# Latent attention block and gated convolution block with residual layer norms

A Trainium2 kernel in raw Bass, and a series of changes to it. Each change is traced through the code, then its result is given.

Five stages run in turn, each with its own buffers and one instruction stream per engine; most matmul operands are split into high and low F32R halves. Stage B loops over eight head pairs and unrolls a static list of beats: a beat may score one key chunk, take the `Exp` of earlier chunks, transpose ("turn") a finished chunk, multiply it with `v` one beat later, and copy, fold and store a finished unit. Queries, scores and folded outputs share a PSUM ring of five banks, while `ob` accumulates two units in turn. ScalarE writes `Exp` sums to `csum` using the negated maxima that VectorE leaves in `nmax`. Counting semaphores order the engines, some raised ahead with `sem_inc` so that the first waits pass.

## The inputs

The reference program's inputs, by name, type and shape:

~~~text
x: float32 [1, 2048, 1024]
positions: int32 [1, 2048]
meta_tokens: float32 [16, 1024]
ln_g: float32 [2, 1024]
ln_b: float32 [2, 1024]
mla_w_in: float32 [1, 1024, 1696]
mla_q_norm_g: float32 [1, 384]
mla_w_uq: float32 [1, 384, 1536]
mla_kv_norm_g: float32 [1, 256]
mla_w_uk: float32 [1, 256, 1024]
mla_w_uv: float32 [1, 256, 1024]
mla_w_o: float32 [1, 1024, 1024]
conv_w_in: float32 [1, 1024, 4096]
conv_w: float32 [1, 3, 1024]
conv_w_out: float32 [1, 1024, 1024]
~~~

## The kernel

This version passes the check below. Parts that the changes do not touch are left out, as marked.

~~~python
import concourse.bass as bass
import numpy as np
from concourse import mybir
from contextlib import ExitStack
F32 = mybir.dt.float32
F32R = mybir.dt.float32r
I32 = mybir.dt.int32
ALU = mybir.AluOpType
ACT = mybir.ActivationFunctionType
AX = mybir.AxisListType.X
P = 128
D = 1024
KD = D // P
SEQ, META = 2048, 16
T = SEQ + META
PAD = P - META
TP = T + PAD
HEADS, NOPE, ROPE, VH = 16, 64, 32, 64
PAIRS = HEADS // 2
QL, KVL = 384, 256
KQ, KKV = QL // P, KVL // P
DEPTH = 2
ALPHA = float((2 * DEPTH) ** 0.25)
SCALE = float((NOPE + ROPE) ** -0.5)
MASKED = -1e30
RMS_EPS, LN_EPS = 1e-6, 1e-5
CA = 258
NCA = T // CA
MA = KQ + KKV + 1
TURN = float(2 * np.pi)
# ... lines 31 to 33 left out
ROUND = 12582912.0
PI_BELOW = 3.1415925
KCH = [412, 412, 412, 412, 416]
NBLK = T // P
NT = 17
END0 = 2000
LAST0 = 1992
RING = 5
PSLOTS, PSLOTS_OWN = 14, 10
WU = KQ * P
def q_tokens(i):
    return (0, 80) if i == 0 else (T - P, P) if i == NT - 1 else (P * i - 48, P)
def key_chunks(i):
    if i == NT - 1:
        return key_chunks(i - 1) + [(END0, T - END0, [(NBLK, T - LAST0)])]
    n = P * i + 80
    return [(k, min(512, n - k), [(b, min(P, n - b * P)) for b in range(k // P, (min(k + 512, n) + P - 1) // P)])
            for k in range(0, n, 512)]
UNITS = [(0,)] + [(2 * j - 1, 2 * j) for j in range(1, NT // 2 + 1)]
PAIR_UNITS = [(h, u) for u in range(len(UNITS)) for h in range(2)]
TILES = [(h, i, key_chunks(i)) for h, u in PAIR_UNITS for i in UNITS[u]]
TILE_AT = {(h, i): n for n, (h, i, _) in enumerate(TILES)}
FIRST = [sum(len(t[2]) for t in TILES[:n]) for n in range(len(TILES) + 1)]
CHUNKS = FIRST[-1]
# ... lines 58 to 71 left out
def beats():
    beat = [Beat((n, x)) for n, t in enumerate(TILES) for x in range(len(t[2]))]
    start = [FIRST[n] for n in range(len(TILES))] + [CHUNKS]
    at = lambda k: (beat.extend(Beat(None) for _ in range(k + 1 - len(beat))), beat[k])[1]
    exp_at = {}
    for n, t in enumerate(TILES):
        for x in range(len(t[2])):
            k = start[n + 1] + x
            if n + 1 < len(TILES):
                k = min(k, start[n + 2] - 1)
            at(k).exps.append((n, x))
            exp_at[n, x] = k
    for s, (h, u) in enumerate(PAIR_UNITS):
        at(start[max(TILE_AT[h, UNITS[u][0]] - QLEAD, 0)]).queries.append(s)
    turned = [(s, x) for s, (h, u) in enumerate(PAIR_UNITS) for x in range(len(key_chunks(UNITS[u][-1])))]
    ready = []
    for s, x in turned:
        h, u = PAIR_UNITS[s]
        ready.append(READY + max(exp_at[TILE_AT[h, i], x] for i in UNITS[u] if x < len(key_chunks(i))))
    k, n, last = 0, 0, -2
    while n < len(turned):
        waiting = sum(r <= k for r in ready[n:])
        if waiting and (k - last >= 2 or waiting > BACKLOG or k >= CHUNKS):
            at(k).turned = n
            at(k + USED).used = n
            s, x = turned[n]
            if x == len(key_chunks(UNITS[PAIR_UNITS[s][1]][-1])) - 1:
                at(k + USED + 1).copied = s
                f = next(f for f in range(k + USED + 3, CHUNKS + 99) if at(f).folded is None and (f >= CHUNKS or f in start))
                at(f).folded = s
                at(f + 1).stored = s
            n, last = n + 1, k
        k += 1
    return beat, turned
BACKLOG = 3
READY, USED, QLEAD = 1, 1, 3
BEATS, TURNED = beats()
T_ORDER = [(TILE_AT[PAIR_UNITS[s][0], i], x) for s, x in TURNED for i in UNITS[PAIR_UNITS[s][1]] if x < len(key_chunks(i))]
T_NUMBER = {FIRST[n] + x: k for k, (n, x) in enumerate(T_ORDER)}
def t_bank(n):
    _, i, _ = TILES[n]
    return 0 if i == 0 or i % 2 else 1
PADS = {}
for _n, (_h, _i, _chunks) in enumerate(TILES):
    if _i == NT - 1:
        PADS[FIRST[_n + 1] - 1] = (0, END0 - LAST0)
    elif _i % 2 and _i < NT - 2:
        _w = _chunks[-1][1]
        PADS[FIRST[_n + 1] - 1] = (_w, _w + 48)
PAD_ORDER = sorted(PADS)
# ... lines 122 to 130 left out
USES = ring_uses()
BANK = {use: n % RING for n, use in enumerate(USES)}
NKV, NU = 10, len(PAIR_UNITS)
# ... lines 134 to 137 left out
def stage_a(nc, keep, dram):
    cq_hi, cq_lo, ckv_hi, ckv_lo, rot, k_rot, ident = keep
    x_a, w_a, pos, rope_c, gains, ident_d = dram
    with ExitStack() as ctx:
        sb = lambda n, s, d=F32: ctx.enter_context(nc.sbuf_tensor(n, s, d))
        sem = lambda n: ctx.enter_context(nc.semaphore(n))
# ... lines 144 to 155 left out
        banks = ctx.enter_context(nc.psum_tensor("a_banks", [P, 8, 512], F32))
# ... lines 157 to 169 left out
        def _(sp):
            sp.dma_start(g_sb[:, :], gains).then_inc(consts_in, 16)
            sp.dma_start(rc[:, :], rope_c).then_inc(consts_in, 16)
            sp.dma_start(ident[:, :], ident_d).then_inc(consts_in, 16)
            for m in range(MA):
                if m >= 2:
                    sp.wait_ge(w_lo_done, m - 1)
                sp.dma_start(flat(w_st[m % 2]), w_a[m]).then_inc(w_in[m % 2], 16)
                if m == 1:
                    sp.dma_start(x_raw[:, :, :], x_a[0]).then_inc(x_in, 16)
            sp.dma_start(ppos[:, :], pos[:, 0:CA].to_broadcast([P, CA])).then_inc(pos_in, 16)
            with sp.Fori(1, NCA) as c:
                sp.wait_ge(x_split, c + 0)
                sp.dma_start(x_raw[:, :, :], x_a[c]).then_inc(x_in, 16)
                sp.wait_ge(sined, c + 0)
                sp.dma_start(ppos[:, :], pos[:, bass.ds(c * CA, CA)].to_broadcast([P, CA])).then_inc(pos_in, 16)
            sp.wait_ge(consts_in, 48)
        @block.scalar
        def _(act):
            for m in range(MA):
                act.wait_ge(w_in[m % 2], 16 * (m // 2 + 1))
                nc.scalar.activation(w_hi[:, m].rearrange("p k c -> p (k c)"), flat(w_st[m % 2]), ACT.Copy).then_inc(w_hi_done, 1)
            act.wait_ge(w_lo_done, MA)
            with act.Fori(0, NCA) as c:
                cols = bass.ds(c * CA, CA)
                act.wait_ge(angle, c + 1)
                nc.scalar.activation(rot[64:P, cols], ang[64:P, :], ACT.Sin).then_inc(sined, 1)
                for m in range(KQ + KKV):
                    act.wait_ge(proj, c * MA + (m + 1))
                    act.wait_ge(c_split, c * 2 + 2)
                    nc.scalar.activation(craw[:, m, :], banks[:, m, 0:CA], ACT.Copy).then_inc(c_taken, 1)
                act.wait_ge(k_turned, c + 2)
                nc.scalar.activation(ksh[64:96, :], kt[96:P, :], ACT.Copy).then_inc(k_shifted, 1)
                act.wait_ge(k_sum, c + 1)
                nc.scalar.activation(k_rot[96:P, cols], k_rot[64:96, cols], ACT.Copy).then_inc(k_done, 1)
                act.wait_ge(ms_done, c + 1)
                nc.scalar.activation(rt[:, :, :], ms[:, :, :], ACT.Sqrt).then_inc(rooted, 1)
                act.wait_ge(normed, c + 1)
                nc.scalar.activation(cq_hi[:, :, cols], craw[:, 0:KQ, :], ACT.Copy).then_inc(c_hi, 1)
                nc.scalar.activation(ckv_hi[:, :, cols], craw[:, KQ:, :], ACT.Copy).then_inc(c_hi, 1)
        @block.gpsimd
        def _(pool):
            nc.gpsimd.memset(zero[:, :], 0.0).then_inc(zero_set, 1)
            pool.wait_ge(zero_set, 1)
            nc.gpsimd.memset(means[:, 0, :], 1.0 / QL).then_inc(means_set, 1)
            nc.gpsimd.memset(means[:, 1, :], 1.0 / KVL).then_inc(means_set, 1)
            nc.gpsimd.memset(rot[0:64, :], 1.0).then_inc(means_set, 1)
            pool.sem_inc(x_used, 2)
            with pool.Fori(0, NCA // 2) as i:
                for par in range(2):
                    c = i * 2 + par
                    pool.wait_ge(x_in, c * 16 + 16)
                    pool.wait_ge(x_used, c + 1)
                    round_hi(nc, x_hi[:, par], x_raw[:, :, :], zero).then_inc(xh_done, 1)
                    pool.wait_ge(xh_done, c + 1)
                    nc.gpsimd.tensor_tensor(x_lo[:, par], x_raw[:, :, :], x_hi[:, par].bitcast(F32), ALU.subtract).then_inc(x_split, 1)
# ... lines 226 to 253 left out
        def _(dve):
# ... lines 255 to 261 left out
            STEPS = 15
            with dve.Fori(0, NCA) as c:
                cols = bass.ds(c * CA, CA)
                steps = [0]
                def then(ins):
                    steps[0] += 1
                    ins.then_inc(dve_step, 1)
                    dve.wait_ge(dve_step, c * STEPS + steps[0])
# ... lines 270 to 279 left out
                then(nc.vector.tensor_tensor(ang[hp, :], ang[hp, :], turns[hp, :], ALU.add))
                nc.vector.tensor_scalar(ang[hp, :], ang[hp, :], PI_BELOW, -PI_BELOW, ALU.min, ALU.max).then_inc(angle, 1)
                dve.wait_ge(c_taken, c * (KQ + KKV) + 2 * KQ + KKV)
                nc.vector.tensor_tensor(sq[:, 0:KQ, :], craw[:, 0:KQ, :], craw[:, 0:KQ, :], ALU.mult).then_inc(squared, 1)
# ... lines 284 to 286 left out
                dve.wait_ge(sined, c + 1)
                nc.vector.tensor_tensor(kt[hp, :], banks[hp, MA - 1, 0:CA], rot[hp, cols], ALU.mult).then_inc(k_turned, 1)
                dve.wait_ge(k_shifted, c + 1)
                nc.vector.tensor_tensor(k_rot[64:96, cols], kt[64:96, :], ksh[64:96, :], ALU.add).then_inc(k_sum, 1)
                dve.wait_ge(mean, c + 1)
                nc.vector.tensor_scalar(ms[:, :, :], banks[:, MA:MA + 2, 0:CA], RMS_EPS, None, ALU.add).then_inc(ms_done, 1)
                dve.wait_ge(rooted, c + 1)
                then(nc.vector.reciprocal(rt[:, :, :], rt[:, :, :]))
# ... lines 295 to 307 left out
def stage_b(nc, keep, dram):
# ... lines 309 to 311 left out
    with ExitStack() as ctx:
        sb = lambda n, s, d=F32: ctx.enter_context(nc.sbuf_tensor(n, s, d))
        sem = lambda n: ctx.enter_context(nc.semaphore(n))
        k_hi, k_lo = sb("b_k_hi", [P, 2, T], F32R), sb("b_k_lo", [P, 2, T], F32R)
        v = sb("b_v", [P, NBLK + 1, 2, 2 * VH], F32R)
        q_hi, q_lo = sb("b_q_hi", [P, 2, 2, 2 * P], F32R), sb("b_q_lo", [P, 2, 2, 2 * P], F32R)
        w_st = sb("b_w_st", [P, 512])
        wq_hi, wq_lo = sb("b_wq_hi", [P, 2, KQ, P], F32R), sb("b_wq_lo", [P, 2, KQ, P], F32R)
        wkv_hi, wkv_lo = sb("b_wkv_hi", [P, 2 * KKV, P], F32R), sb("b_wkv_lo", [P, 2 * KKV, P], F32R)
        q_tmp = sb("b_q_tmp", [P, 2 * P])
        p_own = sb("b_p", [P, PSLOTS_OWN, 512])
        pt_hi, pt_lo = sb("b_pt_hi", [P, 2, 4, 2 * P], F32R), sb("b_pt_lo", [P, 2, 4, 2 * P], F32R)
        cmax, nmax, csum = sb("b_cmax", [P, 2, 8]), sb("b_nmax", [P, 8]), sb("b_csum", [P, 16, 8])
        small, fold = sb("b_small", [P, 8]), sb("b_fold", [P, VH])
        o_t, o_sb = sb("b_o_t", [P, 2, 2 * P]), sb("b_o", [P, 2, 2, VH])
        banks = ctx.enter_context(nc.psum_tensor("b_ring", [P, RING, 512], F32))
        tb = ctx.enter_context(nc.psum_tensor("b_transposed", [P, 2, 4, P], F32))
        ob = ctx.enter_context(nc.psum_tensor("b_o_ps", [P, 2, 2 * P], F32))
        w_in, w_hi_done, w_split, zeroed, pad_out = sem("b_w_in"), sem("b_w_hi_done"), sem("b_w_split"), sem("b_zeroed"), sem("b_pad_out")
        tb_set, rope_hi, rope_split, fold_in, rot_scaled = sem("b_tb_set"), sem("b_rope_hi"), sem("b_rope_split"), sem("b_fold_in"), sem("b_rot_scaled")
        kv_prod, kv_hi, kv_split = sem("b_kv_prod"), sem("b_kv_hi"), sem("b_kv_split")
        q_prod, q_turned, q_hi_done, q_split = sem("b_q_prod"), sem("b_q_turned"), sem("b_q_hi_done"), sem("b_q_split")
        scores, m_done, exps, padded = sem("b_scores"), sem("b_m_done"), sem("b_exps"), sem("b_padded")
        t_done, pt_hi_done, pt_split, pv_done = sem("b_t_done"), sem("b_pt_hi_done"), sem("b_pt_split"), sem("b_pv_done")
        o_copied, o_folded, o_done, o_out, dve_step = sem("b_o_copied"), sem("b_o_folded"), sem("b_o_done"), [sem("b_o_out0"), sem("b_o_out1")], sem("b_dve_step")
        zero, zero_set = sb("b_zero", [P, 1]), sem("b_zero_set")
        block = ctx.enter_context(nc.Block())
        def p_slot(e):
            n = e % PSLOTS
            return p_own[:, n] if n < PSLOTS_OWN else k_rot_then_p[:, (n - PSLOTS_OWN) * 512:(n - PSLOTS_OWN + 1) * 512]
# ... lines 342 to 352 left out
        def wait_bank_free(pe, hp, use):
            n = USES.index(use) - RING
            if USES[n] is None:
                n -= RING
            kind, m = USES[n]
            if n < 0:
                if kind == "s":
                    pe.wait_ge(exps, at_exps(hp, m + 1 - CHUNKS))
                else:
                    assert kind == "o"
                    pe.wait_ge(o_done, at_o(hp, tiles_until(m) - len(TILES)))
            elif kind == "kv":
                pe.wait_ge(kv_split, hp * NKV + (m + 1))
            elif kind == "q":
                pe.wait_ge(q_turned, hp * NU + (m + 1))
            elif kind == "o":
                pe.wait_ge(o_done, at_o(hp, tiles_until(m)))
            else:
                pe.wait_ge(exps, at_exps(hp, m + 1))
        def tiles_until(s):
            return sum(len(UNITS[u]) for _, u in PAIR_UNITS[:s + 1])
        def slot_free(eng, hp, e):
            before = e - PSLOTS
            if before >= 0:
                eng.wait_ge(t_done, at_t(hp, T_NUMBER[before] + 1))
            else:
                eng.wait_ge(t_done, at_t(hp, T_NUMBER[before + CHUNKS] + 1 - CHUNKS))
        @block.sync
        def _(sp):
            sp.dma_start(fold[:, :], fold_d).then_inc(fold_in, 16)
            sp.wait_ge(zeroed, 1)
            for half in range(2):
# ... lines 385 to 416 left out
            for h in range(2):
                sp.wait_ge(o_out[h], 16 + 16 * (len(UNITS) + 1) * PAIRS)
        @block.gpsimd
        def _(pool):
# ... lines 421 to 448 left out
        def _(act):
            for h in range(2):
                nc.scalar.activation(k_hi[64:P, h, :], k_rot[64:P, :], ACT.Copy).then_inc(rope_hi, 1)
            act.wait_ge(rope_split, 2)
            with act.Fori(0, PAIRS) as hp:
                key = 0
                for c, w in enumerate(KCH):
                    act.wait_ge(kv_prod, at_kv_prod(hp, c + 1))
                    bank = banks[:, BANK["kv", c]]
                    for h in range(2):
                        nc.scalar.activation(k_hi[0:64, h, key:key + w], bank[64 * h:64 * h + 64, 0:w], ACT.Copy).then_inc(kv_hi, 1)
                    key += w
                act.wait_ge(pv_done, at_pv(hp, 0))
                for c in range(5):
                    act.wait_ge(kv_prod, at_kv_prod(hp, 5 + c + 1))
                    nb, rows = (4, P) if c < 4 else (1, T - LAST0)
                    nc.scalar.activation(v[0:rows, 4 * c:4 * c + nb, :, 0:VH],
                                         banks[0:rows, BANK["kv", 5 + c], 0:nb * P].rearrange("p (b h d) -> p b h d", h=2, d=VH),
                                         ACT.Copy).then_inc(kv_hi, 1)
                for b in BEATS:
                    if b.copied is not None:
                        s = b.copied
                        w = P * len(UNITS[PAIR_UNITS[s][1]]) if PAIR_UNITS[s][1] else 80
                        last = max(k for k, (a, _) in enumerate(TURNED) if a == s)
                        act.wait_ge(pv_done, at_pv(hp, last + 1))
                        act.wait_ge(o_folded, at_folded(hp, s - 1))
                        nc.scalar.activation(o_t[:, s % 2, 0:w], ob[:, s % 2, 0:w], ACT.Copy).then_inc(o_copied, 1)
                    for n, x in b.exps:
                        _, i, chunks = TILES[n]
                        rows, w, e = q_tokens(i)[1], chunks[x][1], FIRST[n] + x
                        col = END0 - LAST0 if chunks[x][0] == END0 else 0
                        if x == 0:
                            act.wait_ge(m_done, hp * len(TILES) + (n + 1))
                        slot_free(act, hp, e)
                        nc.scalar.activation(p_slot(e)[0:rows, col:col + w], banks[0:rows, BANK["s", e], 0:w], ACT.Exp,
                                             bias=nmax[0:rows, n % 8:n % 8 + 1],
                                             accum_out=csum[0:rows, n % 16, x:x + 1]).then_inc(exps, 1)
                    if b.turned is not None:
                        s, x = TURNED[b.turned]
                        h, u = PAIR_UNITS[s]
                        for i in UNITS[u]:
                            if x < len(key_chunks(i)):
                                n = TILE_AT[h, i]
                                rows, nb, bank = q_tokens(i)[1], len(key_chunks(i)[x][2]), t_bank(n)
                                act.wait_ge(t_done, at_t(hp, T_NUMBER[FIRST[n] + x] + 1))
                                act.wait_ge(pv_done, at_pv(hp, b.turned - 1))
                                nc.scalar.activation(pt_hi[:, b.turned % 2, 0:nb, bank * P:bank * P + rows], tb[:, bank, 0:nb, 0:rows], ACT.Copy).then_inc(pt_hi_done, 1)
                    for s in b.queries:
                        h, u = PAIR_UNITS[s]
                        w = unit_tokens(u)[1]
                        if u >= 2:
                            act.wait_ge(scores, hp * CHUNKS + FIRST[TILE_AT[h, UNITS[u - 2][-1]] + 1])
                        act.wait_ge(q_turned, hp * NU + (s + 1))
                        nc.scalar.activation(q_hi[:, h, u % 2, 0:w], q_tmp[:, 0:w], ACT.Copy).then_inc(q_hi_done, 1)
        @block.tensor
        def _(pe):
            for free, n in ((exps, RING), (t_done, PSLOTS + 8), (pt_split, 8), (pv_done, 2), (kv_prod, 1), (q_prod, 1),
                            (o_copied, 2), (o_folded, 2), (o_done, 2)):
                pe.sem_inc(free, n)
            pe.wait_ge(tb_set, 1)
            pe.wait_ge(fold_in, 16)
            pe.wait_ge(rope_split, 2)
            with pe.Fori(0, PAIRS) as hp:
# ... lines 512 to 529 left out
                for b in BEATS:
# ... lines 531 to 539 left out
                    if b.folded is not None:
                        s = b.folded
                        h, u = PAIR_UNITS[s]
                        wait_bank_free(pe, hp, ("o", s))
                        pe.wait_ge(o_copied, at_copied(hp, s + 1))
                        for k, i in enumerate(UNITS[u]):
                            rows = q_tokens(i)[1]
                            last = nc.tensor.matmul(banks[0:rows, BANK["o", s], k * VH:k * VH + VH], o_t[:, s % 2, k * P:k * P + rows],
                                                    fold[:, :], start=True, stop=True)
                        last.then_inc(o_folded, 1)
                    if b.turned is not None:
                        s, x = TURNED[b.turned]
                        h, u = PAIR_UNITS[s]
                        for i in UNITS[u]:
                            if x < len(key_chunks(i)):
                                n = TILE_AT[h, i]
                                e, rows, bank = FIRST[n] + x, q_tokens(i)[1], t_bank(n)
                                k = T_NUMBER[e]
                                pe.wait_ge(exps, at_exps(hp, e + 1))
                                if e in PADS:
                                    pe.wait_ge(padded, hp * len(PADS) + (PAD_ORDER.index(e) + 1))
# ... lines 561 to 567 left out
                    if b.scores:
# ... lines 569 to 572 left out
                        if x == 0:
                            pe.wait_ge(q_split, at_q_split(hp, PAIR_UNITS.index((h, u)) + 1))
                            pe.wait_ge(kv_split, hp * NKV + 5)
                        wait_bank_free(pe, hp, ("s", e))
                        k0, w = chunks[x][0:2]
                        c0 = q_tokens(i)[0] - unit_tokens(u)[0]
                        split_matmul(nc, banks[0:rows, BANK["s", e], 0:w],
                                     q_hi[:, h, u % 2, c0:c0 + rows], q_lo[:, h, u % 2, c0:c0 + rows],
                                     k_hi[:, h, k0:k0 + w], k_lo[:, h, k0:k0 + w], True, True).then_inc(scores, 1)
                    if b.used is not None:
                        s, x = TURNED[b.used]
                        h, u = PAIR_UNITS[s]
                        tiles = [i for i in UNITS[u] if x < len(key_chunks(i))]
                        n = TILE_AT[h, tiles[-1]]
                        if x == 0:
                            pe.wait_ge(kv_split, hp * NKV + 10)
                            pe.wait_ge(o_copied, at_copied(hp, s))
                        pe.wait_ge(pt_split, at_split(hp, T_NUMBER[FIRST[n] + x] + 1))
                        blocks = key_chunks(tiles[-1])[x][2]
                        for c, (vb, keys) in enumerate(blocks):
                            has = [i for i in tiles if c < len(key_chunks(i)[x][2])]
                            lo_col = 0 if len(has) == len(UNITS[u]) else P
                            hi_col = 80 if u == 0 else 2 * P
                            first = x == 0 and c == 0
                            end = x == len(key_chunks(UNITS[u][-1])) - 1 and c == len(blocks) - 1
                            out = ob[:, s % 2, lo_col:hi_col]
                            nc.tensor.matmul(out, v[0:keys, vb, h, :], pt_hi[0:keys, b.used % 2, c, lo_col:hi_col],
                                             start=first, stop=False)
                            last = nc.tensor.matmul(out, v[0:keys, vb, h, :], pt_lo[0:keys, b.used % 2, c, lo_col:hi_col],
                                                    start=False, stop=end)
                        last.then_inc(pv_done, 1)
        @block.vector
        def _(dve):
            nc.vector.memset(tb[:, :, :, :], 0.0).then_inc(tb_set, 1)
            for h in range(2):
                dve.sem_inc(o_out[h], 16)
            nc.vector.tensor_scalar(rot[:, :], rot[:, :], SCALE, None, ALU.mult).then_inc(rot_scaled, 1)
            for h in range(2):
                dve.wait_ge(rope_hi, h + 1)
                nc.vector.tensor_tensor(k_lo[64:P, h, :], k_rot[64:P, :], k_hi[64:P, h, :].bitcast(F32), ALU.subtract).then_inc(rope_split, 1)
            dve.wait_ge(rot_scaled, 1)
            STEPS = sum((i < NT - 1) + 2 * (len(c) > 1) + 1 for _, i, c in TILES)
            with dve.Fori(0, PAIRS) as hp:
                steps = [0]
                def then(ins):
                    steps[0] += 1
                    ins.then_inc(dve_step, 1)
                    dve.wait_ge(dve_step, hp * STEPS + steps[0])
# ... lines 621 to 629 left out
                for c in range(5):
                    dve.wait_ge(kv_hi, hp * 15 + (10 + c + 1))
                    nb, rows = (4, P) if c < 4 else (1, T - LAST0)
                    nc.vector.tensor_tensor(v[0:rows, 4 * c:4 * c + nb, :, VH:],
                                            banks[0:rows, BANK["kv", 5 + c], 0:nb * P].rearrange("p (b h d) -> p b h d", h=2, d=VH),
                                            v[0:rows, 4 * c:4 * c + nb, :, 0:VH].bitcast(F32), ALU.subtract).then_inc(kv_split, 1)
                for b in BEATS:
                    for s in b.queries:
                        t0, w = unit_tokens(PAIR_UNITS[s][1])
                        dve.wait_ge(q_prod, at_q_prod(hp, s + 1))
                        dve.wait_ge(q_split, at_q_split(hp, s))
                        nc.vector.tensor_tensor(q_tmp[:, 0:w], banks[:, BANK["q", s], 0:w], rot[:, t0:t0 + w], ALU.mult).then_inc(q_turned, 1)
                    if b.scores:
                        n, x = b.scores
                        h, i, chunks = TILES[n]
                        rows, w, e = q_tokens(i)[1], chunks[x][1], FIRST[n] + x
                        one = len(chunks) == 1
                        dve.wait_ge(scores, hp * CHUNKS + (e + 1))
                        if x == len(chunks) - 1 and i < NT - 1:
                            then(nc.vector.memset(banks[0:META if i == 0 else 64, BANK["s", e], w - 64:w], MASKED))
                        top = nmax[0:rows, n % 8:n % 8 + 1] if one else cmax[0:rows, n % 2, x:x + 1]
                        ins = nc.vector.tensor_reduce(top, banks[0:rows, BANK["s", e], 0:w], AX, ALU.max, negate=one)
                        if one:
                            ins.then_inc(m_done, 1)
                        elif x == len(chunks) - 1:
                            then(ins)
                            nc.vector.tensor_reduce(nmax[0:rows, n % 8:n % 8 + 1], cmax[0:rows, n % 2, 0:len(chunks)], AX, ALU.max,
                                                    negate=True).then_inc(m_done, 1)
                    if b.turned is not None:
                        s, x = TURNED[b.turned]
                        h, u = PAIR_UNITS[s]
                        for i in UNITS[u]:
                            if x < len(key_chunks(i)):
                                n = TILE_AT[h, i]
                                rows, nb, bank = q_tokens(i)[1], len(key_chunks(i)[x][2]), t_bank(n)
                                part = (slice(None), b.turned % 2, slice(0, nb), slice(bank * P, bank * P + rows))
                                dve.wait_ge(pt_hi_done, hp * CHUNKS + (T_NUMBER[FIRST[n] + x] + 1))
                                nc.vector.tensor_tensor(pt_lo[part], tb[:, bank, 0:nb, 0:rows], pt_hi[part].bitcast(F32), ALU.subtract).then_inc(pt_split, 1)
                    if b.stored is not None:
                        s = b.stored
                        h, u = PAIR_UNITS[s]
                        for k, i in enumerate(UNITS[u]):
                            n = TILE_AT[h, i]
                            rows, count = q_tokens(i)[1], len(key_chunks(i))
                            total = csum[0:rows, n % 16, 0:1]
                            if count > 1:
                                then(nc.vector.reduce_sum(small[0:rows, 2 * k:2 * k + 1], csum[0:rows, n % 16, 0:count], axis=AX))
                                total = small[0:rows, 2 * k:2 * k + 1]
                            then(nc.vector.reciprocal(small[0:rows, 2 * k + 1:2 * k + 2], total))
                            if k == 0:
                                dve.wait_ge(o_folded, at_folded(hp, s + 1))
                                dve.wait_ge(o_out[h], hp * (16 * (len(UNITS) + 1)) + (16 * u + 16))
                            nc.vector.tensor_scalar(o_sb[0:rows, h, k], banks[0:rows, BANK["o", s], k * VH:k * VH + VH],
                                                    small[0:rows, 2 * k + 1:2 * k + 2], None, ALU.mult).then_inc(o_done, 1)
                assert steps[0] == STEPS, (steps, STEPS)
NTC = TP // P
HALF = 512
CD = 344
NCD = T // CD
DRING = 5
GATE_C, GATE_U, GATE_B, GATE_Z = range(4)
GATES = [(g, t0, w) for g in (GATE_C, GATE_U) for t0, w in [(CD * c, CD) for c in range(NCD)]] + \
        [(g, META + HALF * c, HALF) for g in (GATE_B, GATE_Z) for c in range(SEQ // HALF)]
assert len(GATES) % DRING == 0
def round_hi(nc, out, x, zero):
    shape = list(x.shape)
    none = zero[:, 0:1] if len(shape) == 2 else zero[:, 0:1].rearrange("p (a b) -> p a b", b=1)
    return nc.gpsimd.tensor_tensor(out, x, none.to_broadcast(shape), ALU.add)
def row_norm(nc, dve, then, y, stats, var_done, rooted, root_count, normed):
    for half in range(2):
        nc.vector.bn_stats(stats[:, 6 * half:6 * half + 6], y[:, half * HALF:half * HALF + HALF])
    dve.drain()
    then(nc.vector.bn_aggr(stats[:, 12:14], stats[:, 0:12]))
    nc.vector.tensor_scalar(stats[:, 14:15], stats[:, 13:14], LN_EPS, None, ALU.add).then_inc(var_done, 1)
    dve.wait_ge(rooted, root_count)
    then(nc.vector.reciprocal(stats[:, 16:17], stats[:, 15:16]))
# ... lines 706 to 710 left out
NORM_STEPS = 6
def stage_c(nc, ident, ident_d, dram):
    x_t, x_rows, o_d, w_z, w_o, ln, h_d, h_t_d = dram
    with ExitStack() as ctx:
        sb = lambda n, s, d=F32: ctx.enter_context(nc.sbuf_tensor(n, s, d))
        sem = lambda n: ctx.enter_context(nc.semaphore(n))
        ps = lambda n: ctx.enter_context(nc.psum_tensor(n, [P, 2, HALF], F32))
# ... lines 718 to 804 left out
        def _(act):
            act.sem_inc(ht_out, 16)
            for n, (w, k, half) in enumerate(pieces):
                act.wait_ge(w_in[n % 2], 16 * (n // 2 + 1))
                nc.scalar.activation((wz_hi, wo_hi)[w][:, k, half * HALF:half * HALF + HALF], w_st[:, n % 2], ACT.Copy).then_inc(w_hi_done, 1)
            def silu(i, par):
                t = i * 2 + par
# ... lines 812 to 815 left out
            def gate_hi(i, par):
                t = i * 2 + par
                for half in range(2):
                    act.wait_ge(tg_done, t * 2 + (half + 5))
                    act.wait_ge(wo_done, t * 2 + 2)
                    nc.scalar.activation(gt_hi[:, half * HALF:half * HALF + HALF], g_ps[:, half], ACT.Copy).then_inc(gt_hi_done, 1)
            def root(i, par):
                act.wait_ge(var_done, i * 2 + (par + 1))
                nc.scalar.activation(stats[:, 15:16], stats[:, 14:15], ACT.Sqrt).then_inc(rooted, 1)
            def store_t(i, par):
                t = i * 2 + par
                act.wait_ge(ht_out, t * 16 + 16)
                for half in range(2):
                    act.wait_ge(th_done, t * 2 + (half + 1))
                    nc.scalar.activation(ht[:, half * HALF:half * HALF + HALF], h_ps[:, half], ACT.Copy).then_inc(ht_done, 1)
                act.wait_ge(ht_done, t * 2 + 4)
                act.dma_start(h_t_d[:, :, bass.ds(t * P, P)].rearrange("k p t -> p k t"),
# ... lines 833 to 922 left out
        def _(dve):
# ... lines 924 to 939 left out
            def residual_norm(i, par):
                t = i * 2 + par
                steps = [0]
                def then(ins):
                    steps[0] += 1
                    ins.then_inc(dve_step, 1)
                    dve.wait_ge(dve_step, t * NORM_STEPS + steps[0])
# ... lines 947 to 971 left out
def stage_d(nc, dram):
    h_t_d, w_conv, taps_d, g_d = dram
    with ExitStack() as ctx:
        sb = lambda n, s, d=F32: ctx.enter_context(nc.sbuf_tensor(n, s, d))
        sem = lambda n: ctx.enter_context(nc.semaphore(n))
# ... lines 977 to 982 left out
        banks = ctx.enter_context(nc.psum_tensor("d_ring", [P, DRING, HALF], F32))
# ... lines 984 to 989 left out
        NG, NF = len(GATES), SEQ // HALF
# ... lines 991 to 996 left out
        def _(sp):
            sp.dma_start(taps[:, :], taps_d).then_inc(taps_in, 16)
            for c in range(NCD):
                if c:
                    sp.wait_ge(h_split, c)
                sp.dma_start(h_raw[:, :, :], h_t_d[:, :, PAD + c * CD:PAD + c * CD + CD].rearrange("k p t -> p k t")).then_inc(h_in, 16)
                if c < 2:
                    sp.dma_start(w_st[:, c], w_conv[0, c]).then_inc(w_in[c], 16)
            def weights(f, gates):
                for j in gates:
                    sp.wait_ge(w_split, f * 4 + (j - 1))
                    sp.dma_start(w_st[:, j % 2], w_conv[f, j]).then_inc(w_in[j % 2], 16)
            def outputs(f):
                for c in range(NF):
                    sp.wait_ge(z_taken, at_z(f, c + 1))
                    sp.dma_start(g_d[f, :, c * HALF:c * HALF + HALF], g[:, c * HALF:c * HALF + HALF]).then_inc(g_out, 16)
            weights(0, (2, 3))
            with sp.Fori(0, KD - 1) as f:
                weights(f + 1, range(4))
                outputs(f)
            outputs(KD - 1)
            sp.wait_ge(g_out, 16 * NF * (KD + 1))
            sp.wait_ge(taps_in, 16)
        @block.gpsimd
        def _(pool):
            nc.gpsimd.memset(zero[:, :], 0.0).then_inc(zero_set, 1)
            pool.wait_ge(zero_set, 1)
            ends = [max(n for n, (g, _, _) in enumerate(GATES) if g == j) + 1 for j in range(4)]
            with pool.Fori(0, KD) as f:
                for j in range(4):
                    pool.wait_ge(w_in[j % 2], f * 32 + 16 * (j // 2 + 1))
                    pool.wait_ge(made, at_made(f, ends[j - 2]) if j >= 2 else at_made(f, ends[j + 2] - NG))
                    round_hi(nc, w_hi[:, j % 2], w_st[:, j % 2], zero).then_inc(w_hi_done, 1)
                    pool.wait_ge(w_hi_done, f * 4 + (j + 1))
                    nc.gpsimd.tensor_tensor(w_lo[:, j % 2], w_st[:, j % 2], w_hi[:, j % 2].bitcast(F32), ALU.subtract).then_inc(w_split, 1)
        @block.scalar
        def _(act):
            for c in range(NCD):
                act.wait_ge(h_in, 16 * (c + 1))
                nc.scalar.activation(h_hi[:, :, c * CD:c * CD + CD], h_raw[:, :, :], ACT.Copy).then_inc(h_hi_done, 1)
            act.wait_ge(taps_in, 16)
            with act.Fori(0, KD) as f:
                for n, (gate, t0, w) in enumerate(GATES):
                    bank, z = banks[:, n % DRING, 0:w], n - (NG - NF)
                    if gate == GATE_C:
                        act.wait_ge(made, at_made(f, n + 1))
                        act.wait_ge(tap2, f + 1)
                        nc.scalar.activation(cu[:, t0:t0 + w], bank, ACT.Copy).then_inc(c_taken, 1)
                    elif gate == GATE_B and t0 == META:
                        act.wait_ge(u_taken, f * NCD + NCD)
                        act.wait_ge(g_out, f * (16 * NF) + 16 * NF)
                        nc.scalar.activation(g[:, :], cu[:, META - 2:T - 2], ACT.Copy, scale=tap(f, 0)).then_inc(tap0, 1)
                    elif gate == GATE_Z:
                        act.wait_ge(made, at_made(f, n + 1))
                        act.wait_ge(z_taken, at_z(f, z - 1))
                        nc.scalar.activation(s[:, z % 2], bank, ACT.Silu).then_inc(silued, 1)
# ... lines 1053 to 1056 left out
            def wait_bank_free(f, n):
                before = (n - DRING) % NG
                last = -1 if n < DRING else 0
                gate = GATES[before][0]
                if gate == GATE_C:
                    pe.wait_ge(c_taken, f * NCD + (before + 1))
                elif gate == GATE_U:
                    pe.wait_ge(u_taken, f * NCD + (before - NCD + 1))
                elif gate == GATE_B:
                    pe.wait_ge(b_taken, at_b(f, before - 2 * NCD + 1 + last * NF))
                else:
                    pe.wait_ge(silued, at_silued(f, before - 2 * NCD - NF + 1 + last * NF))
# ... lines 1069 to 1108 left out
def stage_e(nc, dram):
    g_d, h_d, w_out, ln, out = dram
    NTE = SEQ // P
    with ExitStack() as ctx:
        sb = lambda n, s, d=F32: ctx.enter_context(nc.sbuf_tensor(n, s, d))
        sem = lambda n: ctx.enter_context(nc.semaphore(n))
# ... lines 1115 to 1119 left out
        y_ps = ctx.enter_context(nc.psum_tensor("e_y_ps", [P, 2, 2, HALF], F32))
# ... lines 1121 to 1157 left out
        def _(pool):
            def split_lo(i, par):
                pool.wait_ge(gt_hi_done, i * 2 + (par + 1))
                nc.gpsimd.tensor_tensor(gt_lo[:, par], gt_raw[:, par], gt_hi[:, par].bitcast(F32), ALU.subtract).then_inc(gt_split, 1)
            def affine(i, par):
                t = i * 2 + par
                pool.wait_ge(normed, t + 1)
                nc.gpsimd.tensor_tensor(y[:, par], y[:, par], gb_ln[:, 0], ALU.mult).then_inc(scaled, 1)
                pool.wait_ge(scaled, t + 1)
                nc.gpsimd.tensor_tensor(y[:, par], y[:, par], gb_ln[:, 1], ALU.add).then_inc(affined, 1)
            split_lo(0, 0)
            split_lo(0, 1)
            pool.wait_ge(ln_in, 16)
            with pool.Fori(1, NTE // 2) as i:
                for par in range(2):
                    split_lo(i, par)
                    affine(i - 1, par)
            affine(NTE // 2 - 1, 0)
            affine(NTE // 2 - 1, 1)
        @block.scalar
        def _(act):
            def split_hi(i, par):
                t = i * 2 + par
                act.wait_ge(gt_in[par], i * 16 + 16)
                act.wait_ge(wo_done, t * 2 + 2)
                nc.scalar.activation(gt_hi[:, par], gt_raw[:, par], ACT.Copy).then_inc(gt_hi_done, 1)
            def root(i, par):
                act.wait_ge(var_done, i * 2 + (par + 1))
                nc.scalar.activation(stats[:, 15:16], stats[:, 14:15], ACT.Sqrt).then_inc(rooted, 1)
            for n, (k, half) in enumerate(pieces):
                act.wait_ge(w_in[n % 2], 16 * (n // 2 + 1))
                nc.scalar.activation(wo_hi[:, k, half * HALF:half * HALF + HALF], w_st[:, n % 2], ACT.Copy).then_inc(w_hi_done, 1)
                if n < 2:
                    split_hi(0, n)
            with act.Fori(1, NTE // 2) as i:
                for par in range(2):
                    root(i - 1, par)
                    split_hi(i, par)
            root(NTE // 2 - 1, 0)
            root(NTE // 2 - 1, 1)
        @block.tensor
        def _(pe):
            for free, n in ((gt_split, 2), (wo_done, 4), (y_done, 4)):
                pe.sem_inc(free, n)
            with pe.Fori(0, NTE // 2) as i:
                for par in range(2):
                    t = i * 2 + par
                    pe.wait_ge(gt_split, t + 3)
                    for half in range(2):
                        pe.wait_ge(y_done, t * 2 + (half + 1))
                        cols = slice(half * HALF, half * HALF + HALF)
                        for k in range(KD):
                            pe.wait_ge(w_split, half * KD + k + 1)
                            last = split_matmul(nc, y_ps[:, par, half], gt_hi[:, par, k * P:k * P + P], gt_lo[:, par, k * P:k * P + P],
                                                wo_hi[:, k, cols], wo_lo[:, k, cols], k == 0, k == KD - 1)
                        last.then_inc(wo_done, 1)
        @block.vector
        def _(dve):
            for n, (k, half) in enumerate(pieces):
                cols = slice(half * HALF, half * HALF + HALF)
                dve.wait_ge(w_hi_done, n + 1)
                nc.vector.tensor_tensor(wo_lo[:, k, cols], w_st[:, n % 2], wo_hi[:, k, cols].bitcast(F32), ALU.subtract).then_inc(w_split, 1)
            with dve.Fori(0, NTE // 2) as i:
                for par in range(2):
                    t = i * 2 + par
                    steps = [0]
                    def then(ins):
                        steps[0] += 1
                        ins.then_inc(dve_step, 1)
                        dve.wait_ge(dve_step, t * NORM_STEPS + steps[0])
                    dve.wait_ge(rows_in[par], i * 16 + 16)
                    dve.wait_ge(rows_out[par], i * 16 + 16)
                    for half in range(2):
                        cols = slice(half * HALF, half * HALF + HALF)
                        dve.wait_ge(wo_done, t * 2 + (half + 5))
                        nc.vector.scalar_tensor_tensor(y[:, par, cols], rows[:, par, cols], ALPHA, y_ps[:, par, half], ALU.mult, ALU.add).then_inc(y_done, 1)
                    dve.wait_ge(y_done, t * 2 + 6)
                    row_norm(nc, dve, then, y[:, par], stats, var_done, rooted, t + 1, normed)
                    assert steps[0] == NORM_STEPS, steps
def keep_ab(nc, ctx):
    sb = lambda n, s, d=F32: ctx.enter_context(nc.sbuf_tensor(n, s, d))
# ... lines 1239 to 1281 left out
def program(nc, ins, out):
    scratch = lambda n, s: nc.dram_tensor(n, s, F32, kind="Internal").ap()
# ... lines 1284 to 1288 left out
    with nc.sbuf_tensor("identity_c", [P, P], F32) as ident:
# ... lines 1290 to 1292 left out
def kernel(**inputs):
# ... lines 1294 to 1297 left out
    ins = {n: nc.dram_tensor(n, a.shape, mybir.dt.from_np(a.dtype), kind="ExternalInput").ap() for n, a in arrays.items()}
    out = nc.dram_tensor("out", (SEQ, D), F32, kind="ExternalOutput").ap()
# ... lines 1300 to 1303 left out
~~~

## The check

Each version is built for the chip and then run in the instruction-level simulator with its race detector on. The run must end, and the outputs must be finite and agree with the reference within bounds. A version can fail by a data race (a PSUM bank conflict among them), a semaphore race, a deadlock, NaN or inf, wrong values, a read of memory that it has not written, or a refusal by the build. The simulator fills memory that was never written with NaN and refuses most reads of bytes that still belong to an earlier tile.

## Change 1, to the kernel above

This one passes the check and is taken as given; some later changes start from it.

~~~diff
--- before.py
+++ after.py
@@ -82,29 +82,27 @@
             at(k).exps.append((n, x))
             exp_at[n, x] = k
     for s, (h, u) in enumerate(PAIR_UNITS):
-        at(start[max(TILE_AT[h, UNITS[u][0]] - QLEAD, 0)]).queries.append(s)
+        at(start[max(TILE_AT[h, UNITS[u][0]] - 3, 0)]).queries.append(s)
     turned = [(s, x) for s, (h, u) in enumerate(PAIR_UNITS) for x in range(len(key_chunks(UNITS[u][-1])))]
     ready = []
     for s, x in turned:
         h, u = PAIR_UNITS[s]
-        ready.append(READY + max(exp_at[TILE_AT[h, i], x] for i in UNITS[u] if x < len(key_chunks(i))))
+        ready.append(1 + max(exp_at[TILE_AT[h, i], x] for i in UNITS[u] if x < len(key_chunks(i))))
     k, n, last = 0, 0, -2
     while n < len(turned):
         waiting = sum(r <= k for r in ready[n:])
         if waiting and (k - last >= 2 or waiting > BACKLOG or k >= CHUNKS):
             at(k).turned = n
-            at(k + USED).used = n
+            at(k + 1).used = n
             s, x = turned[n]
             if x == len(key_chunks(UNITS[PAIR_UNITS[s][1]][-1])) - 1:
-                at(k + USED + 1).copied = s
-                f = next(f for f in range(k + USED + 3, CHUNKS + 99) if at(f).folded is None and (f >= CHUNKS or f in start))
-                at(f).folded = s
-                at(f + 1).stored = s
+                at(k + 2).copied = s
+                at(k + 4).folded = s
+                at(k + 5).stored = s
             n, last = n + 1, k
         k += 1
     return beat, turned
 BACKLOG = 3
-READY, USED, QLEAD = 1, 1, 3
 BEATS, TURNED = beats()
 T_ORDER = [(TILE_AT[PAIR_UNITS[s][0], i], x) for s, x in TURNED for i in UNITS[PAIR_UNITS[s][1]] if x < len(key_chunks(i))]
 T_NUMBER = {FIRST[n] + x: k for k, (n, x) in enumerate(T_ORDER)}
@@ -321,7 +319,7 @@
         q_tmp = sb("b_q_tmp", [P, 2 * P])
         p_own = sb("b_p", [P, PSLOTS_OWN, 512])
         pt_hi, pt_lo = sb("b_pt_hi", [P, 2, 4, 2 * P], F32R), sb("b_pt_lo", [P, 2, 4, 2 * P], F32R)
-        cmax, nmax, csum = sb("b_cmax", [P, 2, 8]), sb("b_nmax", [P, 8]), sb("b_csum", [P, 16, 8])
+        cmax, nmax, csum = sb("b_cmax", [P, 2, 8]), sb("b_nmax", [P, 4]), sb("b_csum", [P, 8, 8])
         small, fold = sb("b_small", [P, 8]), sb("b_fold", [P, VH])
         o_t, o_sb = sb("b_o_t", [P, 2, 2 * P]), sb("b_o", [P, 2, 2, VH])
         banks = ctx.enter_context(nc.psum_tensor("b_ring", [P, RING, 512], F32))
@@ -481,8 +479,8 @@
                             act.wait_ge(m_done, hp * len(TILES) + (n + 1))
                         slot_free(act, hp, e)
                         nc.scalar.activation(p_slot(e)[0:rows, col:col + w], banks[0:rows, BANK["s", e], 0:w], ACT.Exp,
-                                             bias=nmax[0:rows, n % 8:n % 8 + 1],
-                                             accum_out=csum[0:rows, n % 16, x:x + 1]).then_inc(exps, 1)
+                                             bias=nmax[0:rows, n % 4:n % 4 + 1],
+                                             accum_out=csum[0:rows, n % 8, x:x + 1]).then_inc(exps, 1)
                     if b.turned is not None:
                         s, x = TURNED[b.turned]
                         h, u = PAIR_UNITS[s]
@@ -647,13 +645,13 @@
                         dve.wait_ge(scores, hp * CHUNKS + (e + 1))
                         if x == len(chunks) - 1 and i < NT - 1:
                             then(nc.vector.memset(banks[0:META if i == 0 else 64, BANK["s", e], w - 64:w], MASKED))
-                        top = nmax[0:rows, n % 8:n % 8 + 1] if one else cmax[0:rows, n % 2, x:x + 1]
+                        top = nmax[0:rows, n % 4:n % 4 + 1] if one else cmax[0:rows, n % 2, x:x + 1]
                         ins = nc.vector.tensor_reduce(top, banks[0:rows, BANK["s", e], 0:w], AX, ALU.max, negate=one)
                         if one:
                             ins.then_inc(m_done, 1)
                         elif x == len(chunks) - 1:
                             then(ins)
-                            nc.vector.tensor_reduce(nmax[0:rows, n % 8:n % 8 + 1], cmax[0:rows, n % 2, 0:len(chunks)], AX, ALU.max,
+                            nc.vector.tensor_reduce(nmax[0:rows, n % 4:n % 4 + 1], cmax[0:rows, n % 2, 0:len(chunks)], AX, ALU.max,
                                                     negate=True).then_inc(m_done, 1)
                     if b.turned is not None:
                         s, x = TURNED[b.turned]
@@ -671,9 +669,9 @@
                         for k, i in enumerate(UNITS[u]):
                             n = TILE_AT[h, i]
                             rows, count = q_tokens(i)[1], len(key_chunks(i))
-                            total = csum[0:rows, n % 16, 0:1]
+                            total = csum[0:rows, n % 8, 0:1]
                             if count > 1:
-                                then(nc.vector.reduce_sum(small[0:rows, 2 * k:2 * k + 1], csum[0:rows, n % 16, 0:count], axis=AX))
+                                then(nc.vector.reduce_sum(small[0:rows, 2 * k:2 * k + 1], csum[0:rows, n % 8, 0:count], axis=AX))
                                 total = small[0:rows, 2 * k:2 * k + 1]
                             then(nc.vector.reciprocal(small[0:rows, 2 * k + 1:2 * k + 2], total))
                             if k == 0:
~~~

## Change 2, on top of change 1

~~~diff
--- before.py
+++ after.py
@@ -97,8 +97,9 @@
             s, x = turned[n]
             if x == len(key_chunks(UNITS[PAIR_UNITS[s][1]][-1])) - 1:
                 at(k + 2).copied = s
-                at(k + 4).folded = s
-                at(k + 5).stored = s
+                f = next(f for f in range(k + 4, CHUNKS + 99) if at(f).folded is None and (f >= CHUNKS or f in start))
+                at(f).folded = s
+                at(f + 1).stored = s
             n, last = n + 1, k
         k += 1
     return beat, turned
@@ -584,7 +585,7 @@
                         n = TILE_AT[h, tiles[-1]]
                         if x == 0:
                             pe.wait_ge(kv_split, hp * NKV + 10)
-                            pe.wait_ge(o_copied, at_copied(hp, s))
+                            pe.wait_ge(o_copied, at_copied(hp, s - 1))
                         pe.wait_ge(pt_split, at_split(hp, T_NUMBER[FIRST[n] + x] + 1))
                         blocks = key_chunks(tiles[-1])[x][2]
                         for c, (vb, keys) in enumerate(blocks):
@@ -599,6 +600,16 @@
                             last = nc.tensor.matmul(out, v[0:keys, vb, h, :], pt_lo[0:keys, b.used % 2, c, lo_col:hi_col],
                                                     start=False, stop=end)
                         last.then_inc(pv_done, 1)
+                    if b.folded is not None:
+                        s = b.folded
+                        h, u = PAIR_UNITS[s]
+                        wait_bank_free(pe, hp, ("o", s))
+                        pe.wait_ge(o_copied, at_copied(hp, s + 1))
+                        for k, i in enumerate(UNITS[u]):
+                            rows = q_tokens(i)[1]
+                            last = nc.tensor.matmul(banks[0:rows, BANK["o", s], k * VH:k * VH + VH], o_t[:, s % 2, k * P:k * P + rows],
+                                                    fold[:, :], start=True, stop=True)
+                        last.then_inc(o_folded, 1)
         @block.vector
         def _(dve):
             nc.vector.memset(tb[:, :, :, :], 0.0).then_inc(tb_set, 1)
~~~

The fold moves to the first free beat from `k + 4` that starts a tile or is at least `CHUNKS`, the tensor engine's `o_copied` wait takes `s - 1`, and a fold block is added after the `used` block. Two things are to be checked: whether `o_folded` rises once per unit, as `at_folded` counts, and whether unit `s` may write its half of `ob` while unit `s - 1` is being copied.

Two blocks on the tensor engine now begin `if b.folded is not None:`, one ahead of `turned` and one after `used`, and each ends in `last.then_inc(o_folded, 1)`. A unit raises `o_folded` by two. Unit 1 finishes turning on beat 4; beat 8 starts no tile, so its fold falls on beat 9, the beat of unit 3's last `used`. ScalarE copies unit 3 into `o_t[:, 1]` on beat 10 after waiting for two folds, meant to be those of units 0 and 1. Unit 0 alone supplied both on beat 6.

The copy's `pv_done` wait covers matmuls up to that `used`, since the Trainium skill's "TensorE: Matmul & The Clock Gate" has them complete in program order. Unit 1's second fold comes after it and still reads `o_t[:, 1]`. Nothing orders the copy's write behind that read.

`ob` is 2,048 bytes per partition, one bank for both halves. With `s - 1`, unit 17's first product on beat 92 need not wait for unit 16's copy on beat 92. That is a second fault, but beat 10 of the first pass comes sooner: the race is on `o_t`.

Verdict: it fails with a data race.

Result: the version failed with a data race.

~~~text
RaceCondition: Single-core race (core 0)
WRITE(b_o_t) without proper synchronization with prior op READ(b_o_t) which is PE instruction #1449, but this WRITE is only synchronized with PE instructions through #1448.
Prior Instruction I-2727 :  PE Matmult wait:S[b_o_copied]>=R[PE_tmp_2556] out=[dt.float32@b_ring_set+1024:[[2560, 80], [1, 64]]] in=[dt.float32@b_fold_set:[[64, 128], [1, 64]], dt.float32@b_o_t_set+256:[[512, 128], [1, 80]]] start_tensor_calc=True stop_tensor_calc=True tile_size=(128, 128) tile_position=(0, 0)  update:S[b_o_folded]++1
Current Instruction I-1421 : ACT Activation wait:S[b_o_folded]>=R[Activation_tmp_1292] out=[dt.float32@b_o_t_set+256:[[512, 128], [1, 256]]] in=[dt.float32@b_o_ps_set+256:[[512, 128], [1, 256]], 0, 1, 0] func=ActivationFunctionType.Copy  update:S[b_o_copied]++1
~~~

## Change 3, on top of change 1

~~~diff
--- before.py
+++ after.py
@@ -97,8 +97,9 @@
             s, x = turned[n]
             if x == len(key_chunks(UNITS[PAIR_UNITS[s][1]][-1])) - 1:
                 at(k + 2).copied = s
-                at(k + 4).folded = s
-                at(k + 5).stored = s
+                f = next(f for f in range(k + 4, CHUNKS + 99) if at(f).folded is None and (f >= CHUNKS or f in start))
+                at(f).folded = s
+                at(f + 1).stored = s
             n, last = n + 1, k
         k += 1
     return beat, turned
~~~

Each unit's fold moves from beat `k + 4` to the first beat from there on that starts a tile, or is at least `CHUNKS`, and holds no other fold, and the store follows one beat later. Two things are to be checked: whether `csum` slot `n % 8` is summed before the tile eight later writes it, and whether the copy's `o_folded` wait is met by a fold that the tensor engine can reach.

Units 0 to 3 finish turning on beats 2, 4, 6 and 8. Tile starts run 0 to 7, 9, 10, 12, so their folds land on 6, 9, 10 and 12 and their stores on 7, 10, 11 and 13. The store's sum or reciprocal of `csum` goes through `then(...)`, complete before VectorE proceeds. Tile 8's `m_done` is raised on beat 9, tile 9's on 11, tile 10's on 13, and `Exp` waits for it. The tightest case is tile 1, summed on 10 against 11; from tile 3 on at least four beats remain. Units 16 and 17, stored on 95 and 100, precede the next pass's maxima on VectorE. No slot is overwritten unread.

The copy of unit `s`, on beat `k + 2`, waits for the folds through unit `s - 2`. The nearest pair is unit 3's copy on beat 10 and unit 1's fold on beat 9; unit 2 has 8 against 6, unit 16 has 92 against 76. A fold waits for its own unit's copy, two or more beats back (beat 6 for unit 1), and for a ring bank held since an earlier beat. The ScalarE work that the fold needs comes before the waiting copy, so no circle closes.

Verdict: it passes the check.

Result: the version passed the check.

## Change 4, to the kernel above

~~~diff
--- before.py
+++ after.py
@@ -653,7 +653,7 @@
                             ins.then_inc(m_done, 1)
                         elif x == len(chunks) - 1:
                             then(ins)
-                            nc.vector.tensor_reduce(nmax[0:rows, n % 8:n % 8 + 1], cmax[0:rows, n % 2, 0:len(chunks)], AX, ALU.max,
+                            nc.vector.tensor_reduce(nmax[0:rows, n % 4:n % 4 + 1], cmax[0:rows, n % 2, 0:len(chunks)], AX, ALU.max,
                                                     negate=True).then_inc(m_done, 1)
                     if b.turned is not None:
                         s, x = TURNED[b.turned]
~~~

The final `tensor_reduce` of a tile with several chunks writes `nmax` column `n % 4` in place of `n % 8`; the other uses of `nmax` stay. Two things are to be checked: whether each tile's `Exp` takes its bias from the `nmax` column that holds that tile's maximum, and whether no column is rewritten before the `Exp` instructions that read it are done.

`key_chunks(4)` spans 592 keys, two chunks, and tile 7 is `(0, 4)`, the first tile with more than one. Its `one` is false, so its maximum goes through the final `tensor_reduce`, now into column `7 % 4`, column 3. ScalarE's `Exp` still takes `bias=nmax[0:rows, n % 8:n % 8 + 1]`, column 7. One-chunk tiles are 0 to 6 and 8, which fill columns 0 to 6; tiles with several chunks now fill only columns 0 to 3. Column 7 has no writer anywhere in the pass. `m_done` rises and lets the `Exp` go, so in the first pass it reads bytes of `nmax` that stage B never wrote, and that read is refused.

Column 3 is rewritten on beat 8. Its earlier reader, tile 3's `Exp`, belongs to beat 4, and VectorE waited for that tile's `pt_hi_done` on beat 6, so no value is lost early.

The same line holds a second fault: tile 12 writes column 0 and reads column 4, which holds tile 4's maximum. Its `Exp` is on beat 18, tile 7's on beat 9, so the unwritten column is met first.

Verdict: it reads memory that it has not written, or goes out of bounds.

Result: the version read memory that it had not written, or went out of bounds.

~~~text
RuntimeError: Attempt to read data for sbuf tensor b_nmax (id: 43) accessed memory that's potentially conflicting with
  - a_tmp (line 142, 
~~~
